# A change to a kernel

A Trainium2 kernel in raw Bass. Each change is traced through the code before it is run; then its result is given, and at the end why.

## The inputs

From the reference program:

~~~python
D_MODEL = 1024
BATCH = 1
SEQ = 256
DEPTH = 2
GRID_W = 64
CTX_LEN = 256
D_FF = 2816
CONV_WIDTH = 31
CONV_PAD = (CONV_WIDTH - 1) // 2
N_Q_HEADS = 16
N_KV_HEADS = 4
HEAD_DIM = 64
WINDOW = 128
BLOCK = 128
ROPE_BASE = 10000.0
NORM_EPS = 1e-6
N_MOD = 9
N_CONV_LAYERS = (DEPTH + 1) // 2
N_ATTN_LAYERS = DEPTH // 2
Q_DIM = N_Q_HEADS * HEAD_DIM
KV_DIM = N_KV_HEADS * HEAD_DIM
N_HEADS = D_MODEL // HEAD_DIM
MOBA_HEADS = N_HEADS // 2
DIL_HEADS = N_HEADS - MOBA_HEADS
MOBA_BLOCK = 256
MOBA_TOPK = 3
MOBA_QCHUNK = 16
DIL_PAIRS = ((128, 1), (512, 4), (2048, 16))
DIL_BLOCK = 128
NSA_HEADS = N_HEADS
NSA_GROUPS = 4
NSA_HPG = NSA_HEADS // NSA_GROUPS
NSA_CMP_LEN = 32
NSA_CMP_STRIDE = 16
NSA_CMP_HIDDEN = 2 * HEAD_DIM
NSA_SEL_BLOCK = 64
NSA_SEL_TOPN = 16
NSA_WINDOW = 512
NSA_WIN_BLOCK = 128
NSA_QCHUNK = 32
NSA_FORCE = 1.0e6
REL_BUCKETS = 32
REL_MAX_DIST = 2048
FFN_HIDDEN = -((-8 * D_MODEL) // (3 * 256)) * 256
PLE_DIM = 256
N_EVEN = (DEPTH + 1) // 2
def setup_inputs(seed=0):
    out = dict(first_inputs(seed))
    for name, value in second_inputs(seed + 1).items():
        if name != "x":
            out[name + "_2"] = value
    return out
def setup_inputs(seed=0):
    import zlib
    import numpy as np
    out = dict(_drawn_inputs(seed))
    spreads = {}
    factors = {'conv_pw1_b': 8.0,
     'conv_dw_b': 5.316,
     'conv_ln_b': 7.179,
     'conv_pw2_b': 4.038,
     'attn_sink': 8.0,
     'norm_mix_2': 8.0,
     'norm_ffn_2': 5.176,
     'norm_ple_2': 200.0,
     'qn_moba_2': 8.0,
     'kn_moba_2': 8.0,
     'qn_dil_2': 8.0,
     'kn_dil_2': 8.0,
     'qn_nsa_2': 8.0,
     'kn_cmp_2': 100.314,
     'kn_slc_2': 8.0,
     'kn_win_2': 8.0,
     'cmp_k_pos_2': 8.0,
     'cmp_k_b1_2': 64.0,
     'cmp_k_b2_2': 187.564,
     'cmp_v_pos_2': 24.371,
     'cmp_v_b1_2': 200.0,
     'cmp_v_b2_2': 64.0}
    for name, (base, spread) in spreads.items():
        noise = np.random.default_rng([zlib.crc32(name.encode()), seed]).standard_normal(out[name].shape)
        drawn = base * np.exp(spread * noise) if base else spread * noise
        out[name] = jnp.asarray(drawn.astype(out[name].dtype))
    for name, factor in factors.items():
        out[name] = (out[name] * factor).astype(out[name].dtype)
    return out
~~~

## The kernel

This version passes the check below. Parts that the changes do not touch are left out, as marked.

~~~python
from contextlib import ExitStack
import numpy as np
import concourse.bass as bass
from concourse import mybir
F32 = mybir.dt.float32
F32R = mybir.dt.float32r
ALU = mybir.AluOpType
ACT = mybir.ActivationFunctionType
AX = mybir.AxisListType
P = 128
D = 1024
DT = D // P
S = 256
HID = 2816
HT = HID // P
NH, HD, NKV = 16, 64, 4
SLAB_K, SLAB_N = 8, 256
SLAB = SLAB_K * SLAB_N
FIRST, SECOND = slice(0, SLAB // 2), slice(SLAB // 2, SLAB)
# ... lines 20 to 25 left out
SP_ = S + 2 * PAD
NCMP = (S - 32) // 16 + 1
EPS = 1e-6
ROOT_EPS = float(np.float32(EPS ** 0.5))
# ... lines 30 to 54 left out
def rope_tables():
# ... lines 56 to 61 left out
    scale = HD ** -0.5
# ... lines 63 to 87 left out
VCOL = {}
# ... lines 89 to 95 left out
    def __init__(self, kind, slabs=0, T=S, mod=None, layer=0, ada=0, gate=None, how=None, gain=None, what=None):
        self.kind, self.slabs, self.T, self.mod, self.layer = kind, slabs, T, mod, layer
        self.ada, self.gate, self.how, self.gain, self.what = ada, gate, how, gain, what
        self.late, self.feeds, self.norm, self.both, self.direct = False, None, None, False, False
# ... lines 100 to 106 left out
def place_operands(plan):
    home = 0
    for st in plan:
        if st.kind == "norm":
            home = 0 if st.T == 2 * S and plan[plan.index(st) + 1].kind != "qkv" else 48
        st.home = home
        st.g_home = 80 if st.T == 2 * S else 0
def make_plan():
    st = [Stage("start"), Stage("ada", ada=10)]
    both = 2 * S
    for layer in range(2):
        st += [Stage("mods", mod=0, layer=layer, gate=None if layer else False),
               Stage("norm", T=both, how="mod", mod=0)]
# ... lines 120 to 122 left out
        st += [Stage("mods", mod=1, layer=layer),
               Stage("norm", T=both, how="mod", mod=1)]
        if layer == 1:
            st.insert(-1, Stage("mods", mod=2, layer=1))
        if layer == 0:
            st += [Stage("pw1", 8, T=both), Stage("conv"), Stage("pw2", 4, T=both, mod=1),
                   Stage("mods", mod=2, layer=0, gate=False),
                   Stage("norm", T=both, how="mod", mod=2),
                   Stage("up", 22, T=both, ada=22), Stage("mods", mod=2, layer=0, gate=True),
                   Stage("down", 12, T=both, mod=2)]
        else:
            st += [Stage("qkv", 6), Stage("att", what="window"), Stage("wo", 4, T=S, mod=1),
                   Stage("norm", T=S, how="mod", mod=2)]
            st += ffn_stages(1, S, mod=2)
    st[-1].both = True
    for layer in range(2):
        st += [Stage("norm", T=S, how="gain", gain=VCOL["norm_mix"] + DT * layer)]
# ... lines 140 to 144 left out
        st += [Stage("wo", 4, T=S, mod=None),
               Stage("norm", T=S, how="gain", gain=VCOL["norm_ffn"] + DT * layer)]
        st += ffn_stages(layer, S)
        st.insert(-1, Stage("pleload", layer=layer))
        st += [Stage("pleproj", 1, layer=layer), Stage("norm", T=S, how="gain", gain=VCOL["norm_ple"] + DT * layer),
               Stage("plegate", 4, layer=layer)]
    st += [Stage("end")]
    for i, norm in enumerate(st):
        if norm.kind == "norm" and norm.how == "gain" and st[i + 1].kind in ("up", "plegate"):
            before = [s for s in st[:i] if s.kind in ("down", "wo")][-1]
            norm.late, st[i + 1].late, before.feeds = True, True, norm
            st[i + 1].norm = norm
    for i, norm in enumerate(st):
        if norm.kind == "norm" and st[i - 1].kind == "plegate":
            st[i - 1].next_norm, norm.carried = norm, True
        if norm.kind == "norm" and not norm.late:
# ... lines 161 to 163 left out
            if st[j].kind in ("down", "pw2", "wo"):
                st[j].direct = norm.direct = True
# ... lines 166 to 168 left out
def plan_with_counts():
    at = dict(up=0, rs=0, inv=0, direct=0, add=0, n=0, m=0, u=0, h=0, sq=0, sum=0, std=0, g=0, q=0, att=0, qk=0, gp=0, ple=0)
    plan = make_plan()
    made, before = 0, None
    for st in plan:
        st.made = made
        st.add0, st.up0, st.rs0 = at["add"], at["up"], at["rs"]
        st.n0, st.m0, st.g0, st.q0, st.qk0, st.att0 = at["n"], at["m"], at["g"], at["q"], at["qk"], at["att"]
        st.gp0, st.ple0, st.inv0, st.direct0 = at["gp"], at["ple"], at["inv"], at["direct"]
        st.u0, st.h0, st.sq0, st.sum0, st.std0 = at["u"], at["h"], at["sq"], at["sum"], at["std"]
# ... lines 179 to 187 left out
        elif st.kind == "norm":
# ... lines 189 to 193 left out
            at["rs"] += 0 if st.how == "mod" else 1
# ... lines 195 to 203 left out
        elif st.kind == "plegate":
            at["ple"] += 4
            at["sq"] += 4 if st.next_norm else 0
        elif st.kind in ("qknorm", "nsa"):
            heads = len(NSA_HEADS) if st.kind == "nsa" else st.slabs
            at["qk"] += heads
            at["sum"] += heads
            at["std"] += heads
        if st.kind in ("down", "pw2", "wo", "ada"):
            at["sq"] += 4
            at["add"] += 3 if st.direct else 4
            at["direct"] += 1 if st.direct else 0
# ... lines 216 to 224 stand in the diff
EXTRA = 10
def landed(n):
    return 16 * (n // 2 + 1)
def ada_loaded(a):
    return 16 if a < 2 else 16 * ((a - EXTRA) // 2 + 1)
def room(m):
    return 1 + m // 2
def freed(m):
    return 2 + m // 2
class Steps:
    def __init__(self, eng, sem):
        self.eng, self.sem, self.n, self.dyn = eng, sem, 0, 0
    def done(self, ins):
        ins.then_inc(self.sem, 1)
        self.n += 1
        self.eng.wait_ge(self.sem, self.n + self.dyn)
# ... lines 241 to 249 left out
def across(ap, n, at=1):
# ... lines 251 to 253 left out
def build(nc, slabs_d, x_d, vec_d, const_d, w2_d, tab_d, hot_d, rope_d, mask_d, p_d, out_d, stop_after=None):
# ... lines 255 to 257 left out
        end.kind = "end"
# ... lines 259 to 263 left out
    with ExitStack() as ctx:
        def sb(name, shape, dt=F32, where=ctx):
            return where.enter_context(nc.sbuf_tensor(name, shape, dt))
        def sem(name):
            return ctx.enter_context(nc.semaphore(name))
# ... lines 269 to 278 left out
        rs = sb("rs", [P, 2 * S])
# ... lines 280 to 283 left out
        eps = sb("eps", [P, 1])
# ... lines 285 to 301 left out
        with ExitStack() as cv:
            ubuf = sb("ubuf", [P, DT, 2, SP_], F32, cv)
# ... lines 304 to 336 left out
            mlp = sb("mlp", [P, 2, SLAB], F32, cm)
        kcsq, kcr = arow[:, 0, 0:64], arow[:, 0, 64:128]
        gate_rows = rs[0:48, 0:S]
        blk = sc[:, :, :].rearrange("p a (b c) -> p (a b) c", c=64).rearrange("p (k l) c -> p k l c", k=2)
        pp = x[:, :, S:2 * S]
        ident = const[:, 0:P]
        headones = const[:, P:2 * P]
        ones = const[:, 2 * P:3 * P]
        rot = const[:, 3 * P:4 * P]
        pick = const[:, NCONST - 4:NCONST]
# ... lines 347 to 352 stand in the diff
        B = [Mod] + [ctx.enter_context(nc.psum_tensor(f"bank{i}", [P, 512], F32)) for i in (5, 6, 7)]
        sums = B[1]
        tok_sums = sums[:, 0:4 * WIDE].rearrange("p (a b) -> p a b", b=WIDE)
        slab_landed = [sem("slab_landed0"), sem("slab_landed1")]
        ada_landed = [sem(f"ada_landed{j}") for j in range(EXTRA)]
        ada_in = [sem("ada_in0"), sem("ada_in1")]
        ada_used = sem("ada_used")
        hi_half = sem("hi_half")
        hi_ready = sem("hi_ready")
        lo_half = sem("lo_half")
# ... lines 363 to 385 left out
        sq_ready = sem("sq_ready")
        sq_added = sem("sq_added")
        sum_done = sem("sum_done")
        std_ready = sem("std_ready")
# ... lines 390 to 409 left out
        d_ready = sem("d_ready")
# ... lines 411 to 489 left out
        def scaled_row(engine, st, k):
            c, s = place(st, k)
            cols = slice(S * s, S * s + S)
# ... lines 493 to 564 left out
        def _(pool):
            nc.gpsimd.memset(eps[:, :], EPS).then_inc(eps_ready, 1)
# ... lines 567 to 589 left out
            def norm_share(st):
                x_final(pool, st)
                pool.wait_ge(rs_ready, st.rs0 + 1)
                for k in range(1, st.items, 2):
                    if k >= 4:
                        pool.wait_ge(h_ready, st.h0 + k - 3)
                    nc.gpsimd.tensor_tensor(ub[:, k % 4, :], x[:, k, 0:S], rs[:, 0:S], ALU.mult).then_inc(u_pool, 1)
# ... lines 597 to 635 left out
        def _(act):
# ... lines 637 to 640 left out
            def hi(n, i=0, per=0, halves=(0, 1)):
# ... lines 642 to 644 left out
                for half in halves:
                    cols, used, ready = ((FIRST, half_used, hi_half), (SECOND, slab_used, hi_ready))[half]
                    if n >= 2:
                        act.wait_ge(used, n - 1 + i * per)
                    nc.scalar.activation(whi[:, n % 2, cols], raw_of(n, cols), ACT.Copy).then_inc(ready, 1)
# ... lines 650 to 666 left out
            def squares(st, first, last):
                for c in range(first, last):
                    if c >= 2:
                        act.wait_ge(sum_done, st.sum0 + c - 1)
                    nc.scalar.activation(sq[:, c % 2, 0:st.T], x[:, c, 0:st.T], ACT.Square).then_inc(sq_ready, 1)
            def root(st):
                act.wait_ge(sum_done, st.sum0 + (1 if st.summed else DT))
                if st.late:
                    nc.scalar.activation(rs[:, 0:st.T], sums[:, 0:st.T], ACT.Sqrt, bias=eps[:, 0:1],
                                         scale=1.0 / D).then_inc(std_ready, 1)
                    return
                if st.both:
                    nc.scalar.activation(rs_tok[:, 2:4], tok_sums[:, 2:4, 0], ACT.Sqrt, bias=eps[:, 0:1],
                                         scale=1.0 / (D * ROOT_EPS * ROOT_EPS))
                n = st.T // P
                nc.scalar.activation(rs_tok[:, 0:n], tok_sums[:, 0:n, 0], ACT.Sqrt,
                                     bias=(eps_sq if st.both else eps)[:, 0:1], scale=1.0 / D).then_inc(std_ready, 1)
            def ada(st):
                for p in range(st.ada // 2):
# ... lines 686 to 689 left out
                    if p in (1, 2):
                        act.wait_ge(x_landed, 16)
                        for g in (2 * p - 2, 2 * p - 1):
                            act.wait_ge(sq_added, st.add0 + g + 1)
                            nc.scalar.activation(sq[:, :, :], x[:, 2 * g:2 * g + 2, :], ACT.Square)\
                                .then_inc(sq_ready, 1)
# ... lines 696 to 732 left out
            def residual(st):
                ks = st.slabs // 4
                hhi, hlo = operand(st.feeds or st)
                def last_squares(m):
                    preload(ACT.Sqrt)
                    act.wait_ge(sq_added, st.add0 + 4)
                    for t in range(2):
# ... lines 740 to 743 left out
                        ins = nc.scalar.activation(sq[:, t, 0:st.T], x[:, 6 + t, 0:st.T], ACT.Square,
                                                   scale=ROOT_EPS if st.both else 1.0)
                        if st.both:
                            g = VCOL["final_g"] + 6 + t
                            ins = nc.scalar.activation(sq[:, t, S:2 * S], x[:, 6 + t, 0:S], ACT.Square,
                                                       scale=vec[:, g:g + 1])
                        ins.then_inc(sq_half if t == 0 else sq_ready, 1)
                def half(i):
                    for c in range(2):
                        for kk in range(ks):
# ... lines 754 to 758 left out
                            if kk == ks - 1:
                                m = st.m0 + c
                                act.wait_ge(acc_free[m % 2], freed(m) + i)
                                if st.feeds:
                                    for t in range(2):
                                        g = st.feeds.gain + 2 * c + t
                                        nc.scalar.activation(hhi[:, bass.ds(2 * c + t + 4 * i, 1), 0:S],
                                                             x[:, bass.ds(2 * c + t + 4 * i, 1), 0:S], ACT.Copy,
                                                             scale=vec[:, bass.ds(g + 4 * i, 1)]).then_inc(h_hi, 1)
                                act.wait_ge(sq_added, st.add0 + c + 1 + 2 * i)
                                ins = nc.scalar.activation(sq[:, :, 0:st.T], x[:, bass.ds(2 * c + 4 * i, 2), 0:st.T],
                                                           ACT.Square, scale=ROOT_EPS if st.both else 1.0)
                                for t in range(2) if st.both else ():
                                    g = VCOL["final_g"] + 2 * c + t + 4 * i
                                    ins = nc.scalar.activation(sq[:, t, S:2 * S], x[:, 2 * c + t + 4 * i, 0:S],
                                                               ACT.Square, scale=vec[:, g:g + 1])
                                ins.then_inc(sq_ready, 1)
# ... lines 776 to 779 left out
                if st.feeds:
                    preload(ACT.Sqrt)
            def norm(st):
# ... lines 783 to 787 left out
                if not st.summed:
                    preload(ACT.Sqrt)
                hhi, hlo = operand(st)
                x_final(act, st)
                if st is not opening:
                    if not st.summed:
# ... lines 794 to 797 left out
                if st.shared:
                    act.wait_ge(rs_spread, st.inv0 + 1)
                    wide = 2 * S if st.both else st.T
                    nc.scalar.activation(rs[:, 0:wide], sums[:, 0:wide], ACT.Copy).then_inc(rs_ready, 1)
                for k in range(st.items):
# ... lines 803 to 810 left out
                    if st.how == "mod":
                        ins = nc.scalar.activation(dst, ub[:, k % 4, :], ACT.Identity,
                                                   bias=mB[:, st.mod, c, s:s + 1])
                    elif k % 2:
                        ins = nc.scalar.activation(dst, ub[:, k % 4, :], ACT.Copy, scale=gain_of(st, c))
# ... lines 816 to 822 left out
            def first_tap(j):
                w, b = VCOL["dw_w"] + CONV_W * j, VCOL["dw_b"] + j
                nc.scalar.activation(v[:, j, :].rearrange("p (s t) -> p s t", s=2), ub2[:, 2 * j:2 * j + 2, 0:S],
                                     ACT.Identity, bias=vec[:, b:b + 1], scale=vec[:, w:w + 1]).then_inc(tap0_ready, 1)
# ... lines 827 to 831 left out
            def diagonals(b):
# ... lines 833 to 835 left out
                for t in range(BLOCK * b, min(BLOCK * b + BLOCK, CONV_W)):
                    for e in range(len(PE_TILES)):
                        at = CONV_W * e + t
                        nc.scalar.activation(diag_hi[:, t % (2 * BLOCK), e, :], ident, ACT.Copy,
                                             scale=tap_hi[:, at:at + 1].bitcast(F32))
                        ins = nc.scalar.activation(diag_lo[:, t % (2 * BLOCK), e, :], ident, ACT.Copy,
                                                   scale=tap_lo[:, at:at + 1])
                ins.then_inc(diag_ready, 1)
            def pw1(st):
# ... lines 845 to 847 left out
                for i in range(4):
# ... lines 849 to 857 left out
                    for t in range(2):
                        at = VCOL["pw1_b"] + DT + t + 2 * i
                        ins = nc.scalar.activation(gate_sb[:, t, :], acc[:, st.m0 % 2, t, :], ACT.Sigmoid,
                                                   bias=vec[:, at:at + 1])
# ... lines 862 to 866 left out
            def conv(st):
                hhi, hlo = operand(st)
                x_final(act, st)
                u_high(6)
                u_high(7)
                for b in range(2, BLOCKS):
                    diagonals(b)
                act.wait_ge(block_used, BLOCKS)
                for j in PE_TILES:
                    ins = nc.scalar.activation(v[:, j, :], conv_out(j), ACT.Identity,
# ... lines 877 to 891 stand in the diff
                    if c >= 2:
                        act.wait_ge(h_ready, st.h0 + c - 1)
                    step.done(nc.scalar.activation(sq[:, c % 2, :], v[:, c, :], ACT.Silu,
                                                   bias=vec[:, VCOL["ln_b"] + c:VCOL["ln_b"] + c + 1]))
                    nc.scalar.activation(hhi[:, c, :], sq[:, c % 2, :], ACT.Copy).then_inc(h_hi, 1)
            def qkv(st):
                for c in range(6):
                    n, m = st.n0 + c, st.m0 + c
                    act.wait_ge(slab_used, n + 1)
                    a = acc[:, m % 2]
# ... lines 902 to 913 left out
            def qknorm(st):
                n, m = st.n0, st.m0
                with act.Fori(0, st.slabs // 2) as i:
                    for c in range(2):
                        act.wait_ge(slab_used, n + c + 1 + 2 * i)
                        nc.scalar.activation(QK[:, bass.ds(4 * i + 2 * c, 2), :], acc[:, (m + c) % 2, :, 0:S], ACT.Copy)
                        nc.scalar.activation(sq[:, c, :], acc[:, (m + c) % 2, :, 0:S], ACT.Square)\
                            .then_inc(acc_free[(m + c) % 2], 1)
                        hi(n + c + 2, i, 2)
                    for c in range(2):
                        act.wait_ge(sum_done, st.sum0 + c + 1 + 2 * i)
                        act.wait_ge(qk_done, st.qk0 + c + 1 + 2 * i)
                        nc.scalar.activation(prod[:, c, :], B[1 + c][:, :], ACT.Sqrt, bias=eps[:, 0:1],
                                             scale=1.0 / HD).then_inc(std_ready, 1)
            def nsa(st):
# ... lines 929 to 938 left out
                def heads(p):
# ... lines 940 to 942 left out
                    nc.scalar.activation(sq[:, c, :], acc[:, (m + p) % 2, :, 0:S], ACT.Square)\
                        .then_inc(acc_free[(m + p) % 2], 1)
                def head_root(p):
                    h = NSA_HEADS.index(p)
                    act.wait_ge(sum_done, st.sum0 + h + 1)
                    act.wait_ge(qk_done, st.qk0 + h + 1)
                    nc.scalar.activation(prod[:, h % 2, :], B[1 + h % 2][:, :], ACT.Sqrt, bias=eps[:, 0:1],
                                         scale=1.0 / HD).then_inc(std_ready, 1)
                def hidden(kv):
                    act.wait_ge(hid_done, kv + 1)
                    nc.scalar.activation(hid[:, kv, :, :].rearrange("p a b -> p (a b)"), B[3 * kv][:, 0:64],
                                         ACT.Gelu_apprx_tanh, bias=vec[:, VCOL["cmp_b1"] + kv:VCOL["cmp_b1"] + kv + 1])\
# ... lines 955 to 975 left out
                step.done(nc.scalar.activation(kf, B[0][:, 64:128], ACT.Identity,
                                               bias=vec[:, VCOL["cmp_k_b2"]:VCOL["cmp_k_b2"] + 1]))
                nc.scalar.activation(kcsq[:, :], kf, ACT.Square).then_inc(cmp_act, 1)
# ... lines 979 to 982 left out
                nc.scalar.activation(kcr[:, :], B[0][:, 128:192], ACT.Sqrt, bias=eps[:, 0:1], scale=1.0 / HD)\
# ... lines 984 to 1021 left out
            def att(st):
                A0 = 32 * st.att0
                def exps(u):
# ... lines 1025 to 1027 left out
                    for s in range(2 if st.what == "nsa" else 1):
                        ins = nc.scalar.activation(probs(st, u)[:, keys * s:keys * (s + 1)],
                                                   probs(st, u)[:, keys * s:keys * (s + 1)], ACT.Exp,
                                                   bias=sp[:, 2 + s:3 + s], accum_out=sp[:, 4 + s:5 + s])
# ... lines 1032 to 1093 left out
            def plegate(st):
                def pair_squares(c):
                    act.wait_ge(ple_added, st.ple0 + c + 1)
                    nc.scalar.activation(sq8[:, 2 * c:2 * c + 2, :], x[:, 2 * c:2 * c + 2, 0:S], ACT.Square)\
                        .then_inc(sq_ready, 1)
# ... lines 1099 to 1116 left out
        def _(dve):
            step = Steps(dve, dve_step)
            def lo(n, i=0, per=0, halves=(0, 1)):
                if n >= NS:
                    return
                for half in halves:
                    cols, ready, low = ((FIRST, hi_half, lo_half), (SECOND, hi_ready, lo_ready))[half]
                    dve.wait_ge(ready, n + 1 + i * per)
                    nc.vector.tensor_tensor(wlo[:, n % 2, cols], raw_of(n, cols),
                                            whi[:, n % 2, cols].bitcast(F32), ALU.subtract).then_inc(low, 1)
# ... lines 1127 to 1141 left out
            def inverse(st):
                dve.wait_ge(std_ready, st.std0 + 1)
                if st.late:
                    nc.vector.reciprocal(rs[:, 0:st.T], rs[:, 0:st.T]).then_inc(rs_ready, 1)
                else:
                    n = 4 if st.both else st.T // P
                    nc.vector.reciprocal(rs_tok[:, 0:n], rs_tok[:, 0:n]).then_inc(inv_ready, 1)
            def ada(st):
                for g in range(4):
                    dve.wait_ge(sq_ready, st.sq0 + g + 1)
                    dve.wait_ge(sq_added, st.add0 + g + 1)
                    nc.vector.tensor_tensor(prod[:, :, :], prod[:, :, :], sq[:, :, :], ALU.add).then_inc(sq_added, 1)
# ... lines 1154 to 1177 left out
            def norm(st):
# ... lines 1179 to 1191 left out
                def low(k):
                    c, s = place(st, k)
                    cols = slice(S * s, S * s + S)
# ... lines 1195 to 1220 left out
            def up_late(st):
                n, m = st.n0, st.m0
                a, b = acc[:, m % 2, :, 0:S], acc[:, (m + 1) % 2, :, 0:S]
                scale = across(rs[:, 0:S], 2)
                ghi, glo = gated_operand(st)
                dve.wait_ge(rs_ready, st.rs0)
                with dve.Fori(0, 11) as i:
                    lo(n + 2, i, 2, (0,))
                    dve.wait_ge(slab_used, n + 1 + 2 * i)
                    nc.vector.tensor_tensor(gate_sb[:, :, 0:S], a, scale, ALU.mult).then_inc(acc_free[m % 2], 1)
# ... lines 1231 to 1233 left out
                    nc.vector.tensor_tensor(prod[:, :, S:2 * S], b, scale, ALU.mult).then_inc(acc_free[(m + 1) % 2], 1)
# ... lines 1235 to 1242 left out
                    nc.vector.tensor_tensor(glo[:, tiles, 0:S], prod[:, :, 0:S], ghi[:, tiles, 0:S].bitcast(F32),
                                            ALU.subtract).then_inc(g_lo, 1)
            def up(st):
# ... lines 1246 to 1250 left out
                for first, count, ada in ((0, both, True), (both, 11 - both, False)):
# ... lines 1252 to 1256 left out
                    with dve.Fori(0, count) as i:
# ... lines 1258 to 1262 left out
                        nc.vector.tensor_tensor(prod[:, :, 0:T], gate_sb[:, :, 0:T], acc[:, (m + 1) % 2, :, 0:T],
                                                ALU.mult).then_inc(acc_free[(m + 1) % 2], 1)
# ... lines 1265 to 1267 left out
                        nc.vector.tensor_tensor(glo[:, tiles, 0:T], prod[:, :, 0:T],
                                                ghi[:, tiles, 0:T].bitcast(F32), ALU.subtract).then_inc(g_lo, 1)
            def residual(st):
# ... lines 1271 to 1276 left out
                step.done(nc.vector.memset(prod[:, :, 0:wide], 0.0))
                if st.kind == "pw2":
                    b2 = VCOL["pw2_b"]
                    step.done(nc.vector.tensor_tensor(gb[:, :, :], mG[:, 1], across(vec[:, b2:b2 + DT], 2, 2), ALU.mult))
                    for c in range(DT):
                        for s in range(2):
                            ins = nc.vector.tensor_scalar(x[:, c, S * s:S * s + S], x[:, c, S * s:S * s + S],
                                                          gb[:, c, s:s + 1], None, ALU.add)
                    step.done(ins)
                def half(i):
                    for c in range(2):
                        m = st.m0 + c
                        for kk in range(ks):
                            n = st.n0 + ks * c + kk
                            last = st.direct and (i, c, kk) == (1, 1, ks - 1)
                            if kk == ks - 1:
# ... lines 1293 to 1295 left out
                                if st.mod is None:
                                    tiles = bass.ds(2 * c + 4 * i, 2)
                                    ins = nc.vector.tensor_tensor(x[:, tiles, 0:S], x[:, tiles, 0:S],
                                                                  acc[:, m % 2, :, 0:S], ALU.add)
                                else:
                                    for t in range(2):
                                        for s in range(st.T // S):
                                            at = bass.ds((2 * c + t) * 2 * S + S * s + i * (8 * S), S)
                                            g = bass.ds(16 * st.mod + 2 * (2 * c + t) + s + 8 * i, 1)
                                            ins = nc.vector.scalar_tensor_tensor(
                                                xf[:, at], acc[:, m % 2, t, S * s:S * s + S], mGf[:, g],
                                                xf[:, at], ALU.mult, ALU.add)
# ... lines 1308 to 1312 left out
                                if st.feeds:
                                    for t in range(2):
# ... lines 1315 to 1317 left out
                                        nc.vector.scalar_tensor_tensor(
                                            hlo[:, tile, 0:S], x[:, tile, 0:S], vec[:, bass.ds(g + 4 * i, 1)],
                                            hhi[:, tile, 0:S].bitcast(F32), ALU.mult, ALU.subtract)\
                                            .then_inc(h_ready, 1)
                                dve.wait_ge(sq_ready, st.sq0 + c + 1 + 2 * i)
                                dve.wait_ge(sq_added, st.add0 + c + 1 + 2 * i)
                                nc.vector.tensor_tensor(prod[:, :, 0:wide], prod[:, :, 0:wide], sq[:, :, 0:wide],
                                                        ALU.add).then_inc(sq_added, 1)
# ... lines 1326 to 1328 left out
            def chain(first, last):
                for i in range(first, last):
# ... lines 1331 to 1340 left out
                    nc.vector.scalar_tensor_tensor(tile, ub2[:, 2 * j:2 * j + 2, t:t + S], vec[:, w:w + 1], tile,
                                                   ALU.mult, ALU.add).then_inc(conv_dve, 1)
            def u_low(j):
                e = j - PE_TILES[0]
                dve.wait_ge(u_split, e + 1)
                nc.vector.tensor_tensor(ulo[:, 2 * e:2 * e + 2, :], ub2[:, 2 * j:2 * j + 2, :],
                                        uhi[:, 2 * e:2 * e + 2, :].bitcast(F32), ALU.subtract).then_inc(ulo_ready, 1)
            def pw1(st):
                nc.vector.memset(ub2[:, :, 0:PAD], 0.0)
                step.done(nc.vector.memset(ub2[:, :, PAD + S:SP_], 0.0))
                w = VCOL["dw_w"] + CONV_W * PE_TILES[0]
                dve.wait_ge(tap_split, 1)
                nc.vector.tensor_tensor(tap_lo[:, :], vec[:, w:w + CONV_W * len(PE_TILES)], tap_hi[:, :].bitcast(F32),
                                        ALU.subtract).then_inc(tap_split, 1)
                a, b = st.m0 % 2, (st.m0 + 1) % 2
                for i in range(4):
# ... lines 1357 to 1365 left out
                    for t in range(2):
                        at = VCOL["pw1_b"] + t + 2 * i
                        ins = nc.vector.scalar_tensor_tensor(
                            ub2[:, 2 * t + 4 * i:2 * t + 4 * i + 2, PAD:PAD + S],
                            acc[:, b, t, :].rearrange("p (s t) -> p s t", s=2), vec[:, at:at + 1],
                            gate_sb[:, t, :].rearrange("p (s t) -> p s t", s=2), ALU.add, ALU.mult)
                    ins.then_inc(acc_free[b], 1)
                    lo(st.n0 + 3 + 2 * i)
            def conv(st):
                hhi, hlo = operand(st)
                u_low(6)
# ... lines 1377 to 1387 stand in the diff
                                                   ALU.mult, ALU.mult).then_inc(u_ready, 1)
                scaled(0)
                scaled(1)
                for c in range(DT):
                    dve.wait_ge(h_hi, st.h0 + c + 1)
                    nc.vector.tensor_tensor(hlo[:, c, :], sq[:, c % 2, :], hhi[:, c, :].bitcast(F32), ALU.subtract)\
                        .then_inc(h_ready, 1)
                    if c + 2 < DT:
                        scaled(c + 2)
            def qkv(st):
                let_pool_load()
                for c in range(6):
# ... lines 1400 to 1409 left out
                    nc.vector.tensor_tensor(tmp, B[1 + j % 2][:, :].rearrange("p (a b) -> p a b", a=2),
                                            across(sin, 2), ALU.mult).then_inc(rope_done, 1)
                    step.done(nc.vector.tensor_tensor(t, t, across(cos, 2), ALU.mult))
                    dve.wait_ge(rope_done, j + 1)
                    step.done(nc.vector.tensor_tensor(t, t, tmp, ALU.add))
            def qknorm(st):
# ... lines 1416 to 1418 left out
                with dve.Fori(0, loops) as i:
# ... lines 1420 to 1422 left out
                    for c in range(2):
                        dve.wait_ge(std_ready, st.std0 + c + 1 + 2 * i)
                        step.done(nc.vector.reciprocal(prod[:, c, :], prod[:, c, :]))
                        tiles = QK[:, bass.ds(2 * c + 4 * i, 2), :]
                        nc.vector.scalar_tensor_tensor(
                            tiles, tiles, vec[:, bass.ds(st.gain + c + 2 * i, 1)],
                            prod[:, c, :].rearrange("p (a b) -> p a b", a=2), ALU.mult, ALU.mult)\
# ... lines 1430 to 1433 left out
            def late_head_norm(i):
                st = [s for s in plan if s.kind == "qknorm"][0]
                c, cols = i // 2, slice(S * (i % 2), S * (i % 2) + S)
                dve.wait_ge(std_ready, st.std0 + c + 7)
                step.done(nc.vector.reciprocal(prod[:, c, cols], prod[:, c, cols]))
                g = st.gain + 6 + c
                step.done(nc.vector.scalar_tensor_tensor(QK[:, 12 + i, :], QK[:, 12 + i, :], vec[:, g:g + 1],
                                                         prod[:, c, cols], ALU.mult, ALU.mult))
                if i % 2:
                    nc.vector.memset(junk[:, :], 0.0).then_inc(qk_done, 1)
            def nsa(st):
                n, m = st.n0, st.m0
                let_pool_load()
                def blocks(kv):
# ... lines 1448 to 1454 left out
                    nc.vector.tensor_tensor(dst, src, pos, ALU.add).then_inc(cmp_dve, 1)
                def head_norm(p):
                    h, j = NSA_HEADS.index(p), NSA_ROWS[p]
                    dve.wait_ge(std_ready, st.std0 + h + 1)
                    step.done(nc.vector.reciprocal(prod[:, h % 2, :], prod[:, h % 2, :]))
                    tiles = QK[:, 2 * j:2 * j + 2, :]
                    nc.vector.scalar_tensor_tensor(
                        tiles, tiles, vec[:, st.gain + j:st.gain + j + 1],
                        prod[:, h % 2, :].rearrange("p (a b) -> p a b", a=2), ALU.mult, ALU.mult).then_inc(qk_done, 1)
# ... lines 1464 to 1480 left out
                nc.vector.tensor_tensor(vcmp[:, :, :], B[3][0:16, 0:256].rearrange("p (a b) -> p a b", a=4),
                                        across(w2[0:16, 192:256], 4), ALU.add).then_inc(cmp_dve, 1)
                lo(n + Q3)
                dve.wait_ge(cmp_act, 2)
                step.done(nc.vector.reciprocal(kcr[:, :], kcr[:, :]))
                kf = kcmp[:, :, :].rearrange("p a b -> p (a b)")
                nc.vector.scalar_tensor_tensor(kf, kf, vec[:, VCOL["kn_cmp"]:VCOL["kn_cmp"] + 1], kcr[:, :],
                                               ALU.mult, ALU.mult).then_inc(cmp_dve, 1)
# ... lines 1489 to 1496 left out
                for q, ncol, at in ((0, 7, P + 31), (1, NCMP, 31)):
# ... lines 1498 to 1505 left out
                    nc.vector.tensor_tensor(pc, pc, across(cst[:, 0, :], ncol, 2), ALU.subtract).then_inc(cmp_dve, 1)
                dve.wait_ge(gates_ready, 1)
                for q, ncol in ((0, 7), (1, NCMP)):
# ... lines 1509 to 1515 left out
                    nc.vector.tensor_tensor(pc, pc, across(cst[:, 2, :], ncol, 2), ALU.mult).then_inc(cmp_dve, 1)
            def att(st):
# ... lines 1518 to 1528 left out
                def biased(u):
                    q, b, h = rows_of(u), u % 6, head_of(u)
                    keys = 512 if win else P * (q + 1)
                    for v in (u, u + 1):
                        dve.wait_ge(s_ready, A0 + v + 1)
                        dve.wait_ge(t_ready, A0 + v + 1)
                        bias = mask[:, q, :] if win else bt[:, head_of(v), P * (1 - q):S]
# ... lines 1536 to 1567 left out
                def out_lo(pair):
                    dve.wait_ge(o_hi, A0 // 4 + pair + 1)
                    nc.vector.tensor_tensor(olo[:, pair, :], out_bank(st, pair)[:, 0:S],
                                            ohi[:, pair, :].bitcast(F32), ALU.subtract).then_inc(o_lo, 1)
# ... lines 1572 to 1597 left out
            def pleload(st):
                phi, plo = ple_operand(st)
                dve.wait_ge(p_split, 2 * st.layer + 1)
                nc.vector.tensor_tensor(plo, ptok[:, :, :], phi.bitcast(F32), ALU.subtract).then_inc(p_split, 1)
            def pleproj(st):
                lo(st.n0 + 2)
            def plegate(st):
                dve.wait_ge(rs_ready, st.rs0)
                for c in range(4):
# ... lines 1607 to 1615 left out
                    nc.vector.tensor_tensor(xx, xx, t, ALU.add).then_inc(ple_added, 1)
# ... lines 1617 to 1624 left out
        def _(pe):
# ... lines 1626 to 1675 left out
            def stay_busy(count, bank=B[3]):
                for _ in range(count):
                    nc.tensor.matmul(bank[:, 0:P], ident, ident, start=True, stop=True)
# ... lines 1679 to 1706 left out
            def added_sums(st):
# ... lines 1708 to 1710 left out
                ins.then_inc(sum_done, 1)
# ... lines 1712 to 1719 left out
            def pair_sums(st, c):
                pe.wait_ge(sq_ready, st.sq0 - 3 + c)
# ... lines 1722 to 1724 left out
            def turned_sums(st):
                if st.carried:
                    stay_busy(10)
                    pair_sums(st, 3).then_inc(sum_done, 1)
# ... lines 1729 to 1732 left out
                if st.direct:
                    pe.wait_ge(sq_half, st.direct0)
                    token_sums(st, sq, 0, False, False)
                    pe.wait_ge(sq_ready, st.sq0)
                    ins = token_sums(st, sq, 1, False, True)
                ins.then_inc(sum_done, 1)
# ... lines 1739 to 1760 left out
            def norm(st):
# ... lines 1762 to 1768 left out
                if st.summed:
                    turned_sums(st)
                else:
                    for c in range(DT):
                        pe.wait_ge(sq_ready, st.sq0 + c + 1)
                        token_sums(st, sq, c % 2, c == 0, c == DT - 1).then_inc(sum_done, 1)
                stay_busy(6 if st.carried else 3)
                spread(st)
                follows = plan[plan.index(st) + 1]
                stay_busy(4 if follows.ada else 8 if follows.kind == "up" else 11)
# ... lines 1779 to 1782 left out
            def up_late(st):
# ... lines 1784 to 1786 left out
                tiles_of(n, m, operand(st), S, paced=st, mid=st.norm).then_inc(slab_used, 1)
# ... lines 1788 to 1845 left out
            def conv(st):
                stay_busy(13)
# ... lines 1848 to 1856 left out
                                           (uhi[:, 2 * e:2 * e + 2, t:t + S], ulo[:, 2 * e:2 * e + 2, t:t + S]),
                                           t == 0, t == CONV_W - 1)
                    ins.then_inc(block_used, 1)
                def mean_of(c, first=False, last=False):
                    return nc.tensor.matmul(B[2][:, :], ones, v[:, c, :], start=first, stop=last)
                m = st.m0 + 2
                pe.wait_ge(conv_dve, CHAIN)
                for j in DVE_EARLY + DVE_LATE:
                    mean_of(j, first=(j == 0))
                pe.wait_ge(acc_free[0], 1 + (m + 1) // 2)
                pe.wait_ge(acc_free[1], 1 + m // 2)
# ... lines 1868 to 1878 stand in the diff
                    pe.wait_ge(acc_free[(st.m0 + j) % 2], freed(st.m0 + j))
                    if j >= 2:
                        pe.wait_ge(rope_done, j - 1)
                    nc.tensor.matmul(B[1 + j % 2][:, :], rot, t, start=True, stop=True).then_inc(rot_done, 1)
                for c in range(6):
                    n, m = st.n0 + c, st.m0 + c
                    slab_there(n)
                    set_free(m)
                    if c < 5:
                        ins = tiles_of(n, m, operand(st), S if c < 4 else 2 * S, paced=st if c == 0 else None)
# ... lines 1889 to 1893 left out
            def qknorm(st):
                n, m = st.n0, st.m0
                with pe.Fori(0, st.slabs // 2) as i:
# ... lines 1897 to 1900 left out
                    for c in range(2):
                        pe.wait_ge(acc_free[(m + c) % 2], freed(m + c) + i)
                        nc.tensor.matmul(B[1 + c][:, :], headones, sq[:, c, :], start=True, stop=True)\
                            .then_inc(sum_done, 1)
            def nsa(st):
# ... lines 1906 to 1912 left out
                def head_sums(p):
                    h = NSA_HEADS.index(p)
                    pe.wait_ge(acc_free[(m + p) % 2], freed(m + p))
                    nc.tensor.matmul(B[1 + h % 2][:, :], headones, sq[:, h % 2, :], start=True, stop=True)\
                        .then_inc(sum_done, 1)
                def hidden(kv):
                    pe.wait_ge(mlp_landed[kv], 16)
                    pe.wait_ge(cmp_dve, kv + 1)
                    for k in range(16):
                        ins = nc.tensor.matmul(B[3 * kv][:, 0:64], mlp[:, kv, P * k:P * k + P], blk[:, kv, k, :],
# ... lines 1923 to 1944 left out
                nc.tensor.matmul(B[0][:, 64:128], w2[:, 0:P], hid[:, 0, :, :].rearrange("p a b -> p (a b)"),
                                 start=True, stop=True).then_inc(cmp_pe, 1)
                for g in range(NKV):
                    ins = nc.tensor.matmul(B[3][0:16, HD * g:HD * g + HD], hid[:, 1, 2 * (g % 2) + g // 2, :],
# ... lines 1949 to 1952 left out
                nc.tensor.matmul(B[0][:, 128:192], headones, kcsq[:, :], start=True, stop=True).then_inc(cmp_pe, 1)
# ... lines 1954 to 1964 left out
                for q in range(2):
                    ins = nc.tensor.transpose(B[3][:, 48 * q:48 * q + 48], gate_rows[:, P * q:P * q + P],
# ... lines 1967 to 1969 left out
                for q, ncol in ((0, 7), (1, NCMP)):
                    if q:
                        pe.wait_ge(gates_ready, 1)
                    for hh in range(8):
                        for par in range(2):
                            bank = B[(1, 2, 3, 0)[2 * q + par]]
                            rows = slice(64 * par, 64 * par + 64)
# ... lines 1977 to 1983 left out
            def att(st):
# ... lines 1985 to 2024 left out
                def scores(u):
# ... lines 2026 to 2030 left out
                    if ab and u == 0:
                        pe.wait_ge(std_ready, st.std0)
# ... lines 2033 to 2219 left out
~~~

## The check

Each version is built for the chip and then run in the instruction-level simulator with its race detector on. The run must end, and the outputs must be finite and agree with the reference within bounds. A version can fail by a data race, a semaphore race, a deadlock, NaN or inf, wrong values, a read of memory that it has not written, or a refusal by the build. The simulator fills memory that was never written with NaN and refuses most reads of bytes that still belong to an earlier tile. The race detector takes semaphore waits and drains, with what follows from them, as order. Queue order serves between TensorE's matmuls and transposes, except in the row-tile case below; on another engine it does not order a compute instruction's write after an earlier compute instruction's read, whatever the distance. It also counts as data races, when nothing orders them, two engines on one PSUM bank and 32-partition quadrant, reads included; two matmuls from different row tiles of one tiling mode into one bank and quadrant; and two Pool instructions in which different Q7 cores both read or both write the same 16 partitions, the cores being counted from each operand's start partition. A wait on an engine's compute instruction covers its earlier compute instructions. Most reads of SBUF or PSUM bytes last written under another tensor's name are refused, padding included.

## Change 1, to the kernel above

~~~diff
--- before.py
+++ after.py
@@ -216,9 +216,9 @@
         if st.kind in ("norm", "conv"):
             st.summed = st.kind == "norm" and before in ("down", "pw2", "wo", "ada")
             st.summed |= st.carried
-            at["sq"] += 0 if st.summed else DT
-            at["sum"] += 1 if st.summed else DT
-            at["std"] += 1
+            at["sq"] += 0 if st.summed else DT if st.kind == "norm" else 2 * DT
+            at["sum"] += 1 if st.summed else DT if st.kind == "norm" else 2
+            at["std"] += 1 if st.kind == "norm" else 2
         if st.kind not in ("mods", "pleload", "pleproj"):
             before = st.kind
     return plan, at["n"]
@@ -347,6 +347,7 @@
         valid = const[:, 4 * P:NCONST - 4].rearrange("p (q c) -> p q c", q=2)
         sq = gate_sb
         ub2 = ubuf[:, :, :, :].rearrange("p a s t -> p (a s) t")
+        ln_sq = ubuf[:, :, :, :].rearrange("p a s t -> p (a s t)")[:, 0:DT * 2 * S].rearrange("p (a t) -> p a t", t=2 * S)
         ub = prod[:, :, :].rearrange("p a (b c) -> p (a b) c", c=S)
         acc = ctx.enter_context(nc.psum_tensor("acc", [P, 2, 2, 512], F32))
         Mod = ctx.enter_context(nc.psum_tensor("Mod", [P, 512], F32))
@@ -877,15 +878,20 @@
                                                bias=vec[:, VCOL["dw_b"] + j:VCOL["dw_b"] + j + 1])
                     if j != PE_TILES[0]:
                         ins.then_inc(acc_free[(j - PE_TILES[0]) // 2], 1)
-                for c in range(DT):
-                    act.wait_ge(d_ready, c + 1)
-                    if c >= 2:
-                        act.wait_ge(sum_done, st.sum0 + c - 1)
-                    nc.scalar.activation(sq[:, c % 2, :], v[:, c, :], ACT.Square).then_inc(sq_ready, 1)
                 preload(ACT.Sqrt)
-                act.wait_ge(sum_done, st.sum0 + 8)
-                nc.scalar.activation(rs[:, :], sums[:, :], ACT.Sqrt, bias=eps[:, 0:1], scale=1.0 / D)\
-                    .then_inc(std_ready, 1)
+                def ln_root(s):
+                    cols = slice(S * s, S * s + S)
+                    act.wait_ge(sum_done, st.sum0 + s + 1)
+                    nc.scalar.activation(rs[:, cols], sums[:, cols], ACT.Sqrt, bias=eps[:, 0:1], scale=1.0 / D)\
+                        .then_inc(std_ready, 1)
+                for s in range(2):
+                    for c in range(DT):
+                        if (s, c) == (1, 2):
+                            ln_root(0)
+                        cols = slice(S * s, S * s + S)
+                        act.wait_ge(d_ready, DT * s + c + 1)
+                        nc.scalar.activation(ln_sq[:, c, cols], v[:, c, cols], ACT.Square).then_inc(sq_ready, 1)
+                ln_root(1)
                 preload(ACT.Silu)
                 for c in range(DT):
                     act.wait_ge(u_ready, st.u0 + c + 1)
@@ -1377,11 +1383,17 @@
                 u_low(7)
                 chain(69, CHAIN)
                 dve.wait_ge(mean_done, 1)
-                step.done(nc.vector.tensor_scalar(rs[:, :], B[2][:, :], 1.0 / D, None, ALU.mult))
-                for c in range(DT):
-                    nc.vector.tensor_tensor(v[:, c, :], v[:, c, :], rs[:, :], ALU.subtract).then_inc(d_ready, 1)
-                dve.wait_ge(std_ready, st.std0 + 1)
-                step.done(nc.vector.reciprocal(rs[:, :], rs[:, :]))
+                for s in range(2):
+                    cols = slice(S * s, S * s + S)
+                    for c in range(DT):
+                        nc.vector.scalar_tensor_tensor(v[:, c, cols], B[2][:, cols], -1.0 / D, v[:, c, cols],
+                                                       ALU.mult, ALU.add).then_inc(d_ready, 1)
+                for s in range(2):
+                    cols = slice(S * s, S * s + S)
+                    dve.wait_ge(std_ready, st.std0 + s + 1)
+                    ins = nc.vector.reciprocal(rs[:, cols], rs[:, cols])
+                    if s:
+                        step.done(ins)
                 def scaled(c):
                     g = VCOL["ln_g"] + c
                     nc.vector.scalar_tensor_tensor(v[:, c, :], v[:, c, :], vec[:, g:g + 1], rs[:, :],
@@ -1868,11 +1880,13 @@
                 for j in PE_TILES:
                     ins = mean_of(j, last=(j == PE_TILES[-1]))
                 ins.then_inc(mean_done, 1)
-                for c in range(DT):
-                    pe.wait_ge(sq_ready, st.sq0 + c + 1)
-                    nc.tensor.matmul(sums[:, :], ones, sq[:, c % 2, :], start=(c == 0), stop=(c == DT - 1))\
-                        .then_inc(sum_done, 1)
-                stay_busy(32)
+                for s in range(2):
+                    cols = slice(S * s, S * s + S)
+                    for c in range(DT):
+                        pe.wait_ge(sq_ready, st.sq0 + DT * s + c + 1)
+                        ins = nc.tensor.matmul(sums[:, cols], ones, ln_sq[:, c, cols], start=(c == 0), stop=(c == DT - 1))
+                    ins.then_inc(sum_done, 1)
+                stay_busy(24)
             def qkv(st):
                 def rotated(j):
                     t = QK[:, 2 * j:2 * j + 2, :] if j < 4 else kraw[:, :, 0:S]
~~~

### Trace

1. Hunks in order.
- Counts: conv now adds 16 to `sq`, 2 to `sum` and 2 to `std`; an unsummed norm keeps 8, 8, 1.
- New view `ln_sq`, 8 tiles of 512 floats over `ubuf`.
- ACT conv: squares go to `ln_sq` in two column halves (`sq_ready`, `d_ready`). `ln_root(s)` reads `sums` (`B[1]`) into half of `rs`, with `sum_done` and `std_ready`.
- DVE conv: the mean is applied straight from `B[2]` into `v`, with 16 increments of `d_ready`. The reciprocal runs per half of `rs`.
- PE conv: two groups of eight matmuls into halves of `sums`, with one `sum_done` per group; `stay_busy` drops from 32 to 24.

2. Do the counts agree? ACT increments `sq_ready` once per (s, c), so 16. PE increments `sum_done` after c = 7 of each s, so 2. `ln_root` increments `std_ready` twice. These match `2 * DT`, 2 and 2. PE waits run from `sq0 + 1` to `sq0 + 16`. DVE `d_ready` increments run 1 to 16, and the ACT waits `DT * s + c + 1` run 1 to 16. The printed stages after conv use the shifted bases, so the arithmetic is consistent.

3. Does `ln_sq` fit inside `ubuf`? `ubuf` has 8 * 2 * `SP_` floats with `SP_` = 256 + 2 * `PAD`, at least 4096. The view takes 0:4096, under the same tensor name, so no foreign name is involved. Each half-tile is written before PE reads it: PE waits for `sq0 + DT*s + c + 1`, the increment of that exact square. No slot is reused, so removing the ACT waits on `sum_done` for c >= 2 leaves no overwrite.

4. Do earlier readers of `ub2` finish before ACT overwrites it? Three kinds of reader are printed.
- The DVE chain reads `ub2`. ACT's first square waits for `d_ready` >= 1, incremented by a DVE instruction after the chain, and a wait on an engine's compute instruction covers its earlier compute instructions.
- DVE `u_low` precedes the chain's end, so the same wait covers it.
- ACT's own `first_tap` and `u_high` reads need more than queue order. `u_low` waits on `u_split`, and the tap-0 results feed the chain through `tap0_ready`, whose wait falls in omitted lines. The `u_split` path leads through DVE to `d_ready`, hence back to ACT.

PE uses `uhi` and `ulo`, not `ub2`. Whether a later tenant of the bytes from `cv` is loaded on a signal raised before the sums finish stands in omitted lines and is not decided here.

5. Is the DVE subtraction legal and ordered? `scalar_tensor_tensor(v, B[2], -1.0 / D, v, mult, add)` takes one PSUM tensor and one SBUF tensor. The Trainium skill's PSUM page allows VectorE at most one PSUM tensor input, which holds. The value is v - mean. `mean_done` follows PE's waits on `conv_dve`, `acc_free[0]` and `acc_free[1]`, so all eight `v` tiles are complete, DVE's own included. PE writes `sums` in `B[1]` and busy work in `B[3]` meanwhile, neither being `B[2]`.

6. Can half s = 1 of the subtraction disturb ACT reading half s = 0? The columns are 256:512 against 0:256, disjoint in SBUF. `scaled(c)` rewrites `v` only after the wait `std0 + 2`, raised by `ln_root(1)`, which stands behind all 16 squares on ACT. That closes the write after read.

7. Is `rs` sound? ACT writes 0:256 and later 256:512; DVE inverts each after `std0 + 1` and `std0 + 2`. Only the second reciprocal goes through `step.done`, but its completion wait covers the first too. The mean no longer lives in `rs`, so nothing is clobbered.

8. Does the second matmul group damage the first group's sums? The s = 1, c = 0 matmul has `start=True`, which clears written-bits across bank 5 but no data. The s = 0 group had already ended at c = 7, so its values in columns 0:256 remain. Values are not harmed by that.

9. Is ACT's read of the first half ordered against PE's second group? Both touch `B[1]`, all 128 partitions. The ACT order near there is:
- square (1,0), raising `sq_ready` to sq0+9;
- square (1,1), raising it to sq0+10;
- `ln_root(0)`, waiting only for `sum_done` >= sum0+1, then reading `sums[:, 0:256]`;
- square (1,2), raising it to sq0+11.

The PE order is:
- matmul (0,7), raising `sum_done` to sum0+1;
- matmul (1,0), waiting for sq0+9, writing `sums[:, 256:512]`;
- matmul (1,1), waiting for sq0+10, the same columns;
- matmul (1,2), waiting for sq0+11.

Matmul (1,2) is behind the root, since its square is a later ACT instruction. Matmuls (1,0) and (1,1) are not: their waits are met by squares issued before `ln_root(0)`. In the other direction, `ln_root(0)` waits for matmul (0,7) only, not for sum0+2. Nothing orders the ACT read with these two PE writes.

10. Do disjoint columns save it? The columns differ but the bank is one 2 KiB bank, and `ones` spans all four quadrants. The PSUM page of the Trainium skill says collisions go by bank and quadrant, not by address, and that different columns still collide. The check counts it likewise. Overlap is also likely in time: completion of square (1,1) releases matmul (1,1) at the moment ACT may begin the root.

11. What of `ln_root(1)`? It waits for sum0+2, after matmul (1,7), and PE then works in `B[3]` through `stay_busy(24)`. The removed loop had a single root after all eight sums, so its bank read came after the last write. The fault is confined to `ln_root(0)`.

12. Could a deadlock come first? At `ln_root(0)` ACT needs sum0+1, which requires only squares (0,0) to (0,7), already issued. DVE runs all 16 subtractions before its first `std_ready` wait. PE needs only squares. No cycle appears.

13. Weighing: counts, view size, operand rules, values and progress hold on the printed lines. The unordered pair in steps 9 and 10 stands on every schedule by waits alone: ACT's `Sqrt` read of bank 5 against PE matmuls (1,0) and (1,1). The omitted reuse of `ubuf` bytes is only a possibility and ranks below. The forecast is a data race report for the PSUM bank of `sums` during conv.

Verdict before the run: it fails with a data race (chance of passing: 4 in 100).

### Result

The version failed with a data race.

~~~text
PsumBankConflict: PSUM bank conflict (core 0): Activation READ(bank5) and the earlier PE WRITE(bank5) both use PSUM bank 5, partitions 0-31, and nothing orders them: the earlier instruction is PE instruction #2642 and engine Activation is only synchronized with PE instructions through #2640.
Prior Instruction I-7562 :  PE Matmult wait:S[sq_ready]>=18 out=[dt.float32@bank5_set+256:[[512, 128], [1, 256]]] in=[dt.float32@ubuf_set+768:[[4576, 128], [1, 256]], dt.float32@const_set+256:[[546, 128], [1, 128]]] start_tensor_calc=False stop_tensor_calc=False tile_size=(128, 128) tile_position=(0, 0) 
Current Instruction I-1023 : ACT Activation wait:S[sum_done]>=3 out=[dt.float32@rs_set:[[512, 128], [1, 256]]] in=[dt.float32@bank5_set:[[512, 128], [1, 256]], dt.float32@eps_set:[[1, 128], [1, 1]], 0.0009765625, 0] func=ActivationFunctionType.Sqrt  update:S[std_ready]++1
~~~

## Trying a fix

Step 9 found this. PE #2642, waiting `sq_ready` >= 18 and reading `ubuf` at 768, is matmul (1,1); `ln_root(0)`, waiting `sum_done` >= 3, covers PE only through #2640. PE must wait for that root's `std_ready` before its second group.

~~~diff
--- before.py
+++ after.py
@@ -1883,4 +1883,6 @@
                 for s in range(2):
                     cols = slice(S * s, S * s + S)
+                    if s:
+                        pe.wait_ge(std_ready, st.std0 + 1)
                     for c in range(DT):
                         pe.wait_ge(sq_ready, st.sq0 + DT * s + c + 1)
~~~

The wait places all eight second-group matmuls after `ln_root(0)` has read bank 5. No cycle forms: that root needs only `sum0 + 1` and two squares that do not wait on PE's second group. `ln_root(1)` still needs `sum0 + 2`, so its increment comes after the new wait. No count changes. The remaining risk is a hidden fault over the bytes of `ubuf`, whose later users stand in left-out lines. Chance of passing: 80 in 100.

The patched version passed the check.

The run confirms that waiting for `std_ready` at `st.std0 + 1` removes the reported conflict, and no second fault showed; the patched version was not run on a chip. The patch cures the fault. It gives up the possible overlap of `ln_root(0)` with matmuls (1,0) and (1,1), while the later six were already ordered behind that root. The split into column halves and `ln_sq` stay. The doubt about later users of the `ubuf` bytes closes for the simulator only.

## Why change 1 failed

The deciding rule stands in the check and on the PSUM page of the Trainium skill: collisions go by bank and quadrant, not by column. Before the change, the single root waited for `st.sum0 + 8`, the increment of the last matmul into `sums`, so the bank had no writer left in that loop. The PSUM page measures such an overlap on trn2 as an error with mostly wrong reads, so a chip would be harmed whenever the two overlap in time.

The trace in hindsight. The forecast was right. Step 9 decided it, by listing which squares ACT issues before `ln_root(0)` and which matmuls they release; step 10 added that separate columns do not help. Step 4 rested partly on left-out lines, both for the `tap0_ready` wait and for a later tenant of the `ubuf` bytes. The patched version keeps `ln_sq` and the same square waits, and the check accepted it, so that doubt closes for the simulator only. Steps 2, 5 and 12 (counts, the PSUM operand, progress) are likewise consistent with that pass.

To carry over. When one reduction is split into two groups in one PSUM bank and the first result is read early, check which matmuls of the second group no wait orders after that read, and count by bank and quadrant rather than by column. If the second group is made to wait for that read, check that the read needs nothing from the second group.
